# A change to a kernel

A Trainium2 kernel in raw Bass. Each change is traced through the code before it is run; then its result is given, and at the end why.

## The inputs

From the reference program:

~~~python
D_MODEL = 1024
BATCH = 1
SEQ = 256
DEPTH = 2
CHUNK = 64
Q_BLOCK = 128
NORM_EPS = 1e-6
N_MIXERS = 2
N_GDN_LAYERS = (DEPTH + 1) // 2
N_MLA_LAYERS = DEPTH // 2
GDN_K_HEADS = D_MODEL // 128
GDN_V_HEADS = 2 * GDN_K_HEADS
GDN_HEAD_K = 128
GDN_HEAD_V = 128
GDN_CONV = 4
GDN_KEY_DIM = GDN_K_HEADS * GDN_HEAD_K
GDN_VAL_DIM = GDN_V_HEADS * GDN_HEAD_V
GDN_CONV_DIM = 2 * GDN_KEY_DIM + GDN_VAL_DIM
GDN_IN_DIM = GDN_CONV_DIM + GDN_VAL_DIM + 2 * GDN_V_HEADS
MLA_HEADS = D_MODEL // 128
MLA_Q_RANK = 3 * D_MODEL // 8
MLA_KV_RANK = D_MODEL // 4
MLA_NOPE = 128
MLA_ROPE = 64
MLA_V = 128
MLA_IN_DIM = MLA_Q_RANK + MLA_KV_RANK + MLA_ROPE
ROPE_BASE = 10000.0
D_FF = -(-8 * D_MODEL // (3 * 256)) * 256
HEAD_DIM = 64
ROPE_THETA = 10000.0
BLOCK = 128
NEG_INF = -1e30
DA_HEADS = D_MODEL // (2 * HEAD_DIM)
DA_QK = DA_HEADS * 2 * HEAD_DIM
DA_V = DA_HEADS * 2 * HEAD_DIM
WINDOW = 128
SW_HEADS = D_MODEL // HEAD_DIM
SW_KV_HEADS = 4
SW_GROUP = SW_HEADS // SW_KV_HEADS
def setup_inputs(seed=0):
    out = dict(first_inputs(seed))
    for name, value in second_inputs(seed + 1).items():
        if name != "x":
            out[name + "_2"] = value
    return out
def setup_inputs(seed=0):
    import zlib
    import numpy as np
    out = dict(_drawn_inputs(seed))
    spreads = {}
    factors = {'gdn_out_norm': 2.866,
     'mla_q_norm': 8.0,
     'mla_kv_norm': 6.503,
     'ffn_norm_2': 3.323,
     'da_q_norm_2': 5.159,
     'da_k_norm_2': 5.117,
     'da_subln_2': 3.762,
     'kv_norm_2': 8.0,
     'k_norm_2': 8.0,
     'sw_q_norm_2': 8.0,
     'sw_sinks_2': 24.132}
    for name, (base, spread) in spreads.items():
        noise = np.random.default_rng([zlib.crc32(name.encode()), seed]).standard_normal(out[name].shape)
        drawn = base * np.exp(spread * noise) if base else spread * noise
        out[name] = __import__('jax').numpy.asarray(drawn.astype(out[name].dtype))
    for name, factor in factors.items():
        out[name] = (out[name] * factor).astype(out[name].dtype)
    return out
~~~

## The kernel

This version passes the check below. Parts that the changes do not touch are left out, as marked.

~~~python
from contextlib import ExitStack
import math
import concourse.bass as bass
from concourse import mybir
F32 = mybir.dt.float32
F32R = mybir.dt.float32r
I32 = mybir.dt.int32
BF16 = mybir.dt.bfloat16
ALU = mybir.AluOpType
ACT = mybir.ActivationFunctionType
AX_X = mybir.AxisListType.X
P = 128
SEQ = 256
T = SEQ // P
D = 1024
KC = D // P
DFF = 2816
FT = DFF // P
HALF = 512
CHUNK = 64
EPS = 1e-6
KH, VH, GD = 8, 16, 128
# ... lines 23 to 26 left out
GH = 4
GROUPS = VH // GH
GA = GH // 2
GROUP_TILES = 2 * GA + GH
LEVELS = 7
# ... lines 32 to 37 stand in the diff
LAT = QR + KVR + ROPE
HD = 64
DA_HEADS, SW_HEADS, SW_KV = 8, 16, 4
LAMBDA_INIT = 0.8 - 0.6 * math.exp(-0.3 * 0)
RING = 4
SPLIT = 6
# ... lines 44 to 75 left out
class Signals:
    def __init__(self, sem):
# ... lines 78 to 123 left out
        self.conv_done = sem("conv_done")
        self.silu_done = sem("silu_done")
        self.tap_done = sem("tap_done")
        self.z_silu = sem("z_silu")
# ... lines 128 to 146 left out
        self.at_ready = sem("at_ready")
        self.qk_ready = sem("qk_ready")
        self.keys_moved = sem("keys_moved")
        self.turned_stored = sem("turned_stored")
        self.images_stored = sem("images_stored")
        self.turned_loaded = sem("turned_loaded")
        self.inverse_loaded = sem("inverse_loaded")
        self.steps_summed = sem("steps_summed")
        self.p_psum = sem("p_psum")
        self.p_ready = sem("p_ready")
        self.q_psum = sem("q_psum")
        self.less_ready = sem("less_ready")
        self.w_psum = sem("w_psum")
        self.w_ready = sem("w_ready")
        self.r_psum = sem("r_psum")
# ... lines 162 to 170 left out
        self.qs_read = sem("qs_read")
        self.r_ready = sem("r_ready")
        self.vn1_ready = sem("vn1_ready")
# ... lines 174 to 209 left out
        self.first, self.nk, self.pieces = first, nk, nk
# ... lines 211 to 243 left out
def program(nc, a, out):
    with ExitStack() as ctx:
# ... lines 246 to 251 left out
        B = [psum[:, i * HALF:(i + 1) * HALF] for i in range(8)]
# ... lines 253 to 256 left out
        hT = sb("hT", 2 * KC * SEQ, F32R)[:, :].rearrange("p (a k n) -> p a k n", a=2, k=KC)
        with ExitStack() as under:
            arena = under.enter_context(nc.sbuf_tensor("arena", [P, 12288], F32))
        parts = sb("parts", 12288, F32R)
        work = sb("work", 11648)
# ... lines 262 to 327 left out
        def channel(i):
            g, j = divmod(i, GROUP_TILES)
            return (KH + GA * g + j, GA * g + j - GA, 2 * KH + GH * g + j - 2 * GA)[min(j // GA, 2)]
        tile_piece, z_piece = {}, {g: [] for g in range(GROUPS)}
        def add_tiles(first, past):
            for i in range(first, past):
                tile_piece[i] = add([piece(a["gdn_w_in"], 0, KC, channel(i) * P, P)])
# ... lines 335 to 347 stand in the diff
        a_ql = add(quarters(a["mla_w_in"], [(0, QR)]))
        a_kvup = add([piece(a["mla_w_kv_up"], k, 1, c * 1024, 1024) for c in range(2) for k in range(KVR // P)])
# ... lines 350 to 367 left out
        gd_z = [view(arena, 8192 + 2048 * (g % 2), T, GH * GD) for g in range(GROUPS)]
# ... lines 369 to 383 left out
        g_ats = [take(T, GH, P), sb("g_at1", T * GH * P)[:, :].rearrange("p (t h n) -> p t h n", t=T, h=GH)]
        g_vn, g_vd, g_s, g_r = (take(GH, GD) for _ in range(4))
        og_junk = view(work, w_at[0] - 2 * GH * GD, T, GH, GD)
        g_x = take(T, GH, P)
        g_y = take(T, GH, P)
        g_p = take(T, GH, P)
        def g_w(t):
            return g_vd.rearrange("p h n -> p (h n)")[:, t * SEQ:(t + 1) * SEQ].rearrange("p (h n) -> p h n", h=GH)
        free, beside = consts[:, MASKS_AT:MASKS_AT + 9 * P], vectors[:, FIRST_VECTORS:]
        n_upper, n_lower = UPPER * SUB, (SUB - UPPER) ** 2
        key_blocks = [[upper.rearrange("p (j n) -> p j n", n=SUB), lower.rearrange("p (j n) -> p j n", n=SUB - UPPER)]
# ... lines 395 to 405 left out
        def scratch_of(name):
            flat = nc.dram_tensor(name, (T * GH + 1, PER_MATRIX), F32, kind="Internal").ap()
# ... lines 408 to 412 left out
        keys_whole, keys_windows, keys_gaps = scratch_of("keys_scratch")
        key_windows = [keys_windows(UPPER, SUB), keys_windows(SUB - UPPER, SUB - UPPER, UPPER)]
        y_whole, y_windows, y_gaps = scratch_of("y_scratch")
        x_whole, x_windows, x_gaps = scratch_of("x_scratch")
        def matrices(v):
            return v.rearrange("p t h n -> p (t h) n")
# ... lines 419 to 475 left out
        def below(heads):
            return const("level")[:, 0:P].unsqueeze(1).to_broadcast([P, heads, P])
        def per_head(vec, n=GD):
            return vec.unsqueeze(2).to_broadcast([P, vec.shape[1], n])
        def by_head(flat):
            return flat.rearrange("p (h n) -> p h n", h=GH)
        def both(v):
            return v.rearrange("p t h n -> p (t h) n")
        def g_tile(g, t):
            return g * T + t + 1
        def later_blocks(v, first):
            return v[:, first * SUB:P] if len(v.shape) == 2 else v[:, :, first * SUB:P]
        def packed(flat, first):
            cols = P - first * SUB
            return flat[:, 0:GH * cols].rearrange("p (h n) -> p h n", h=GH)
# ... lines 491 to 525 left out
        def split_high(act, n):
# ... lines 527 to 568 left out
        def fill_bank(pe, call, n):
            bank = B[call.banks[n % len(call.banks)]]
# ... lines 571 to 581 left out
        def empty_bank(eng, call, n, odd):
            outs = call.fills[n][1]
            g = call.base + n
            bank = B[call.banks[n % len(call.banks)]]
# ... lines 586 to 603 left out
            for dst, col, n_cols, by in outs:
                src = bank[:, col:col + n_cols]
# ... lines 606 to 610 left out
        def empty_banks(eng, call, odd, first=0):
            for n in range(first, len(call.fills)):
                empty_bank(eng, call, n, odd)
        def pair_fills(source, dst, tiles, by=None):
# ... lines 615 to 643 left out
        def outputs_of(A, bank=6):
# ... lines 645 to 659 left out
        def rotate_gained(own, tt, src, dst, tables, steps=(0, 1, 2), read=None):
# ... lines 661 to 697 left out
        def rotate_chunk(own, tt, src, dst, pairs=halves_of, table=1):
# ... lines 699 to 707 left out
        block = ctx.enter_context(nc.Block())
        @block.sync
# ... lines 710 to 735 stand in the diff
                        sp.dma_start(slot[:, :, m * 256:(m + 1) * 256], src[:, :, m, :]).then_inc(w_ready[n % RING], 16)
                else:
                    sp.dma_start(slot, src).then_inc(w_ready[n % RING], 16)
            sp.wait_ge(s.out_ready, 1)
            sp.dma_start(out[0:P, :], x[:, 0, :]).then_inc(s.stored, 16)
            for h in range(2):
                sp.wait_ge(s.out_ready, 2 + h)
                sp.dma_start(out[P:2 * P, h * HALF:(h + 1) * HALF], x[:, 1, h * HALF:(h + 1) * HALF]).then_inc(s.stored, 16)
            sp.wait_ge(s.stored, 16 * 3)
        @block.tensor
        def _(pe):
# ... lines 747 to 764 left out
            def mm3(out, lhs, rhs, start, stop):
                mm(out, lhs[0], rhs[0], start=start, stop=False)
                mm(out, lhs[0], rhs[1], start=False, stop=False)
                return mm(out, lhs[1], rhs[0], start=False, stop=stop)
# ... lines 769 to 817 left out
            def projection(pr, src, k=None, ready=None, second=None, done=0):
# ... lines 819 to 829 left out
                for t in range(T):
# ... lines 831 to 833 left out
                    for n in range(pr.pieces - TAIL, pr.pieces):
# ... lines 835 to 837 left out
                        if t:
                            last.then_inc(s.piece_used, 1)
                            if k and n == pr.pieces - TAIL:
# ... lines 841 to 848 stand in the diff
                if first == 0:
                    if i == 6:
# ... lines 851 to 858 stand in the diff
                               [hT[:, b, k, :] for b in range(2)], k == 0, k == KC - 1)
                if past == KC:
                    last.then_inc(s.piece_used, 1)
            def z_quarter(g, r, tiles=range(T)):
                w = landed(pe, z_piece[g][r])
# ... lines 864 to 873 stand in the diff
            def beta_and_gate():
                w = landed(pe, a_ba)
                for k in range(KC):
                    if k % 2 == 0:
                        emptied(pe, tp_norm0.base + k // 2)
                    last = mm3(B[4][0:2 * VH, 0:SEQ], [w[b][:, k, :] for b in range(2)],
                               [hT[:, b, k, :] for b in range(2)], k == 0, k == KC - 1)
# ... lines 881 to 884 left out
            def turned_keys(g):
                if g:
                    pe.wait_ge(s.silu_done, 4 * g + 1)
                    pe.wait_ge(s.at_ready, g)
# ... lines 889 to 902 left out
            def gate_rows(g):
                pe.wait_ge(s.gl_ready, 1)
                if g:
                    pe.wait_ge(s.qk_ready, g)
                    pe.wait_ge(s.kq_sq, 2 * g + 2)
                for t in range(T):
                    for h in range(GH):
                        last = mm(B[(4 if g else 0) + t][:, h * P:(h + 1) * P],
                                  gl[:, t, g * GH + h:g * GH + h + 1].to_broadcast([P, P]), const("cum"), start=True, stop=True)
                last.then_inc(s.gb_psum, 1)
            def key_products(g):
                if g:
                    pe.wait_ge(s.diff_ready, g + 1)
                else:
                    pe.wait_ge(s.gcum_ready, 1)
                products_with(g, 4, 0)
            def query_products(g):
                pe.wait_ge(s.silu_done, 4 * g + 2)
                products_with(g, 5, GA)
# ... lines 922 to 939 left out
            def turned_outputs(g, bank):
                pe.wait_ge(s.og_ready, g + 1)
                if g < GROUPS - 1:
                    pe.wait_ge(s.vt_ready, 4 * min(g + 3, GROUPS))
# ... lines 944 to 951 left out
            def heads(bank, lhs, rhs, done):
                for h in range(GH):
                    last = mm(B[bank][:, h * P:(h + 1) * P], lhs(h), rhs(h), start=True, stop=True)
                last.then_inc(done, 1)
            def each_head(g, t, lhs, rhs, of_bank, done):
                for h in range(GH):
                    last = mm(of_bank(B[t])[:, h], lhs[:, t, h, :], rhs(t, h), start=True, stop=True)
                last.then_inc(done, 1)
            def crossed(g):
                pe.wait_ge(s.turned_loaded, 16 * (g + 1))
# ... lines 962 to 989 stand in the diff
                if t == 1:
                    last.then_inc(s.piece_used, 1)
            def output_piece(n):
                for t in range(T):
                    output_half(n, t)
            def outputs(b, n, t):
                return gd_oT[:, n // GH, b, n % GH, t * P:(t + 1) * P]
            def inverted(g, beside):
                crossed(g)
                beside(0)
                first_order(g)
# ... lines 1001 to 1008 stand in the diff
                pe.wait_ge(s.gy_ready, g_tile(g, 1))
                pe.wait_ge(s.vt_ready, 4 * g + 4)
                heads(0, lambda h: g_y[:, 0, h, :], lambda h: g_vt[:, 0, h, :], s.u_psum)
# ... lines 1012 to 1015 left out
                pe.wait_ge(s.qk_ready, g + 1)
# ... lines 1017 to 1025 left out
                pe.wait_ge(s.vn1_ready, g + 1)
                heads(3, lambda h: g_qks[g % 2][:, 1, h, :], lambda h: g_vn[:, h, :], s.o_psum)
            def group_0():
# ... lines 1029 to 1035 left out
                z_quarter(0, 1)
                gate_rows(1)
                tile(13)
                z_quarter(0, 2)
                key_products(1)
# ... lines 1041 to 1104 stand in the diff
                    return B[2 * (c % 2) + t]
                def part(c, r, t):
                    w = landed(pe, F.gu + 4 * c + r)
                    for j in range(2):
                        f = 2 * r + j
                        last = mm3(bank(c, t)[:, :], [hT[:, b, f, t * P:(t + 1) * P] for b in range(2)],
# ... lines 1111 to 1161 left out
            def attention(A, q, k, v, outs=None, ready=None, first_in=None, late=((2, 0), (3, 2)), beside=None, again=None, second=None,
# ... lines 1163 to 1214 left out
                def outputs_in(n):
# ... lines 1216 to 1263 left out
            def outputs_in(n):
                if n == 12:
# ... lines 1266 to 1272 stand in the diff
                for t in range(T):
                    for n in range(tiles):
# ... lines 1275 to 1376 left out
            outputs_in = attention(da_rounds,
# ... lines 1378 to 1420 left out
            outputs_in = attention(sw_rounds, sw_q, sw_k, lambda i, j, kt: w_v[:, kt, i // 2, :], tp_so,
# ... lines 1422 to 1425 left out
        def _(act):
# ... lines 1427 to 1436 left out
            def turned_high(k, t):
                for h in range(2):
                    if k in GAINED:
                        act.wait_ge(s.xg_ready, 4 * GAINED[k] + 2 * t + h + 1)
                        f(turned_tiles(hT, 0, t, h), quads(xg[:, t, h, :]), ACT.Copy).then_inc(s.h_hi, 1)
                    else:
                        act.wait_ge(s.xT_psum, 4 * TURN[k] + 2 * t + h + 1)
                        f(turned_tiles(hT, 0, t, h), quads(B[4 + 2 * t + h][:, :]), ACT.Copy).then_inc(s.h_hi, 1)
# ... lines 1445 to 1460 left out
            def projection(pr, k, done=0):
# ... lines 1462 to 1474 left out
            def ffn(F, k, after=None):
                at = F.f * GU * T
                def gate(c):
                    for t in range(T):
# ... lines 1479 to 1482 left out
                        f(sg[:, c % 2, t, :], B[2 * (c % 2) + t][:, 0:256], ACT.Silu, scale=rs[:, t:t + 1]).then_inc(s.ffn_sg, 1)
# ... lines 1484 to 1544 left out
            def tap(i):
                used(act, tile_piece[i])
                if i >= 4:
                    act.wait_ge(s.silu_done, (i - 4) // 2 + 1)
                f(cv[:, i % 4, :], tile_bank(i), ACT.Copy,
                  scale=cw[:, TAPS - 1, channel(i):channel(i) + 1]).then_inc(s.tap_done, 1)
            def tiles(*which):
                for i in which:
                    tap(i)
                for i in which:
                    split_high(act, tile_piece[i] + SPLIT)
            def silu(pair):
                act.wait_ge(s.conv_done, 2 * pair + 2)
                g, j = divmod(2 * pair, GROUP_TILES)
                f(qkvT[:, g, j:j + 2, :], cv[:, 2 * pair % 4:2 * pair % 4 + 2, :], ACT.Silu).then_inc(s.silu_done, 1)
# ... lines 1560 to 1575 left out
                squared(g, 1, range(T * GA)).then_inc(s.kq_sq, 1)
            def gate_diff(g):
# ... lines 1578 to 1585 stand in the diff
                        last = f(g_p[:, t, h, :], B[(4 if g else 0) + t][:, h * P:(h + 1) * P], ACT.Relu, scale=-1.0,
                                 bias=gcum[:, t, n:n + 1])
                last.then_inc(s.diff_ready, 1)
            def gate_exp(g):
                act.wait_ge(s.diff_ready, g + 1)
                f(both(g_p), both(g_p), ACT.Exp, scale=-1.0).then_inc(s.dexp_ready, 1)
            def copy_v(g):
                act.wait_ge(s.v_psum, g + 1)
                act.wait_ge(s.scales_ready, g + 1)
                for t in range(T):
                    for q in range(GA):
                        f(g_vt[:, t, 2 * q:2 * q + 2, :].rearrange("p h n -> p (h n)"), B[2 + t][:, q * SEQ:(q + 1) * SEQ], ACT.Copy,
                          scale=k_len[g % 2][:, t * GA + q:t * GA + q + 1]).then_inc(s.vt_ready, 1)
            def copy_w(g):
                for t in range(T):
                    act.wait_ge(s.w_psum, g_tile(g, t))
                    f(g_w(t).rearrange("p h n -> p (h n)"), B[t][:, 0:GH * P // 2], ACT.Copy).then_inc(s.w_ready, 1)
            def z_silu(g):
                used(act, z_piece[g][3])
# ... lines 1605 to 1611 stand in the diff
                    for h in range(GH):
                        last = f(og_junk[:, t, h, :], gd_o[g][:, t, h * GD:(h + 1) * GD], ACT.Square,
                                 accum_out=oss[g % 2][:, t * GH + h:t * GH + h + 1])
                last.then_inc(s.og_sq, 1)
            def outputs_high(g, bank):
# ... lines 1617 to 1658 left out
            def z_pieces(g, *which):
                for r in which:
                    split_high(act, z_piece[g][r] + SPLIT)
            def output_pieces(*which):
                for n in which:
                    split_high(act, a_gout.first + n + SPLIT)
# ... lines 1665 to 1679 left out
            gate_exp(1)
            tiles(13)
            silu(6)
            z_pieces(0, 2)
            tiles(14)
            z_pieces(0, 3)
# ... lines 1686 to 1765 stand in the diff
            rope_angles()
            ffn(ffns[0], 1, 2)
            def lengths(bank, first, cols, at):
                for t in range(T):
                    last = f(l_squares[:, t, first:first + cols], B[bank + t][:, 0:cols], ACT.Square, scale=rs[:, t:t + 1],
                             accum_out=lss[:, at + t:at + t + 1])
                last.then_inc(s.lss_done, 1)
            def normed(bank, first, cols, at, done):
                act.wait_ge(s.lss_ready, done)
# ... lines 1775 to 1777 left out
            def latents_high(tiles, done):
                act.wait_ge(s.latT_psum, done)
# ... lines 1780 to 1782 left out
            def keys_out(m):
                act.wait_ge(s.kvup_psum, m + 1)
                f(l_knT[:, 2 * m:2 * m + 2, :].rearrange("p h n -> p (h n)"), B[[6, 7, 2, 3][m]][:, :], ACT.Copy).then_inc(s.kn_ready, 1)
# ... lines 1786 to 1833 left out
            def root(done, c):
                act.wait_ge(s.hss_inv, done + 1)
                f(chunk_stat(c, 8), chunk_stat(c, 8), ACT.Sqrt).then_inc(s.hss_ready, 1)
            for n in range(24):
# ... lines 1838 to 1852 left out
                for t in range(T):
                    dst = groups(d_qk[:, :, c * HALF:(c + 1) * HALF], P)[:, t] if c < 4 else d_v[:, t, 4 * c - 16:4 * c - 12, 0:P]
                    f(dst, quads(banks[t][:, :]), ACT.Copy, scale=rs[:, t:t + 1]).then_inc(s.da_copied, 1)
            def output_squares(h):
                act.wait_ge(da_rounds.end, h + 1)
                for t in range(T):
                    at = 16 * (h // 4) + 4 * t + h % 4
                    last = f(da_sq[:, h, t, :], at_o[:, t, h * P:(h + 1) * P], ACT.Square, accum_out=hss[:, at:at + 1])
                last.then_inc(s.out_sq, 1)
# ... lines 1862 to 1922 left out
        def _(dve):
# ... lines 1924 to 1935 left out
            def residual(pr, t, done):
# ... lines 1937 to 1940 left out
                for h in range(2):
                    at = x[:, t, h * HALF:(h + 1) * HALF]
                    last = tt(at, B[4 + 2 * t + h][:, :], at, ALU.add)
                    if done == s.x_ready:
                        last.then_inc(done, 1)
                if done != s.x_ready:
                    last.then_inc(done, 1)
# ... lines 1948 to 2001 left out
            def projection(pr, k, done=0):
# ... lines 2003 to 2153 left out
            def conv(i):
                n = channel(i)
                bank, c = tile_bank(i), cv[:, i % 4, :]
                dve.wait_ge(s.tap_done, i + 1)
                for lag in range(1, TAPS):
                    last = stt(c[:, lag:SEQ], bank[:, 0:SEQ - lag], cw[:, TAPS - 1 - lag, n:n + 1], c[:, lag:SEQ], ALU.mult, ALU.add)
                    if lag < TAPS - 1:
                        own(last)
                        own.wait()
                last.then_inc(s.conv_done, 1)
            def tiles(*which):
                for i in which:
                    conv(i)
                for i in which:
                    split_low(dve, tile_piece[i] + SPLIT)
            def key_scales(g):
# ... lines 2170 to 2213 left out
            def gate_causal(g):
                dve.wait_ge(s.dexp_ready, g + 1)
                tt(both(g_p), both(g_p), const("incl").unsqueeze(1).to_broadcast([P, T * GH, P]), ALU.mult).then_inc(s.d_ready, 1)
            def key_products(g):
# ... lines 2218 to 2223 stand in the diff
                        last = stt(g_ats[g % 2][:, t, h, :], B[4][:, n * P:(n + 1) * P], minus_beta[g % 2][:, t * GH + h:t * GH + h + 1],
                                   g_p[:, t, h, :], ALU.mult, ALU.mult)
                last.then_inc(s.at_ready, 1)
            def query_products(g):
# ... lines 2228 to 2236 left out
                last.then_inc(s.qk_ready, 1)
            def gated(g):
                dve.wait_ge(s.z_silu, 2 * g + 2)
# ... lines 2240 to 2246 left out
            def outputs_low(g, bank):
                for q in range(GA):
                    dve.wait_ge(s.og_hi, GA * g + q + 1)
                    hi, lo = (gd_oT[:, g, b, 2 * q:2 * q + 2, :] for b in range(2))
                    stt(lo, pairs(B[bank + q][:, :]), gain("gdn_out_norm", 0), hi.bitcast(F32), ALU.mult, ALU.subtract).then_inc(s.og_lo, 1)
# ... lines 2252 to 2304 left out
            def z_pieces(g, *which):
                for r in which:
                    split_low(dve, z_piece[g][r] + SPLIT)
            def output_pieces(*which):
                for n in which:
                    split_low(dve, a_gout.first + n + SPLIT)
            def keys_made(g):
                gate_causal(g)
# ... lines 2313 to 2322 stand in the diff
                    yt = later_blocks(g_y[:, t, :, :], 1)
                    tt(yt, yt, packed(B[t], 1), ALU.add).then_inc(s.less_ready, 1)
            def inverse_ended(g):
                for t in range(T):
                    dve.wait_ge(s.r_psum, g_tile(g, t))
                    yt = later_blocks(g_y[:, t, :, :], 2)
                    tt(yt, yt, packed(B[t], 2), ALU.add).then_inc(s.gy_ready, 1)
# ... lines 2330 to 2334 left out
            def state_read(g):
                dve.wait_ge(s.ks_psum, g + 1)
                dve.wait_ge(s.vt_ready, 4 * g + 4)
                for h in range(GH):
                    last = stt(g_r[:, h, :], B[3][:, h * P:(h + 1) * P], neg_eg1[:, g * GH + h:g * GH + h + 1], g_vt[:, 1, h, :],
                               ALU.mult, ALU.add)
                last.then_inc(s.r_ready, 1)
                dve.wait_ge(s.qs_psum, g + 1)
                tt(g_vd, by_head(B[0][:, :]), per_head(eg1[:, g * GH:(g + 1) * GH]), ALU.mult).then_inc(s.qs_read, 1)
            def second_values(g):
                dve.wait_ge(s.u_psum, g * 2 + 2)
                tt(g_vn, by_head(B[1][:, :]), per_head(beta_of(g, 1)), ALU.mult).then_inc(s.vn1_ready, 1)
# ... lines 2347 to 2352 left out
            def second_out(g):
                dve.wait_ge(s.o_psum, g * 2 + 2)
                dve.wait_ge(s.qs_read, g + 1)
# ... lines 2356 to 2364 left out
            z_pieces(0, 1)
            tiles(13)
            keys_made(1)
            query_products(1)
            z_pieces(0, 2)
            tiles(14)
# ... lines 2371 to 2382 stand in the diff
            split_low(dve, tile_piece[20] + SPLIT)
# ... lines 2384 to 2467 stand in the diff
                dve.wait_ge(s.lss_done, done)
                own(ts(lss[:, at:at + T], lss[:, at:at + T], 1.0 / cols, EPS, ALU.mult, ALU.add))
# ... lines 2470 to 2473 left out
            def latents_low(tiles, done):
                dve.wait_ge(s.lat_hi, done)
# ... lines 2476 to 2658 left out
        def _(pool):
# ... lines 2660 to 2666 left out
            for whole in (x_whole, y_whole):
                pool.dma_start(whole, matrices(g_x)).then_inc(s.images_stored, 16)
            for between, behind in (keys_gaps, x_gaps, y_gaps):
                pool.dma_start(between, blank[0:T * GH + 1, 0:PER_MATRIX - P * P]).then_inc(s.images_stored, 16)
                pool.dma_start(behind, blank[:, 0:P]).then_inc(s.images_stored, 16)
            second_level = CONST["level"][0] + 5 * P
            pool.dma_start(inside, bass.AP(a["consts"].tensor, a["consts"].offset + second_level + SUB,
                                           [[0, P * SHARE // SUB], [SHARE, SUB // SHARE], [1, SUB]])).then_inc(s.images_stored, 16)
            pool.wait_ge(s.late_loaded, 16)
            tt(const("level")[:, 0:P], const("level")[:, 0:P], const("level")[:, P:2 * P], ALU.add).then_inc(s.steps_summed, 1)
            def units_in():
# ... lines 2678 to 2702 stand in the diff
                    own(tt(m, solved_rows[:, 0:rows, j:j + 1].to_broadcast([P, rows, later]),
                           row.to_broadcast([P, rows, later]), ALU.mult))
# ... lines 2705 to 2707 left out
            def images_out(g):
                within = inside.unsqueeze(1).to_broadcast([P, SHARE, SUB])
# ... lines 2710 to 2713 left out
                pool.dma_start(x_windows(SUB, SHARE), turned_rows).then_inc(s.turned_stored, 16)
# ... lines 2715 to 2718 left out
                pool.dma_start(y_windows(SHARE, SUB), kept_rows).then_inc(s.images_stored, 16)
            def images_in(g):
                pool.wait_ge(s.turned_stored, 16 * (g + 1))
# ... lines 2722 to 2731 stand in the diff
                if g < GROUPS - 1:
                    units_in()
                if g == 0:
                    images_in(0)
            images_in(GROUPS - 1)
# ... lines 2737 to 2837 left out
~~~

## The check

Each version is built for the chip and then run in the instruction-level simulator with its race detector on. The run must end, and the outputs must be finite and agree with the reference within bounds. A version can fail by a data race, a semaphore race, a deadlock, NaN or inf, wrong values, a read of memory that it has not written, or a refusal by the build. The simulator fills memory that was never written with NaN and refuses most reads of bytes that still belong to an earlier tile. The race detector takes semaphore waits and drains, with what follows from them, as order. Queue order serves between TensorE's matmuls and transposes, except in the row-tile case below; on another engine it does not order a compute instruction's write after an earlier compute instruction's read, whatever the distance. It also counts as data races, when nothing orders them, two engines on one PSUM bank and 32-partition quadrant, reads included; two matmuls from different row tiles of one tiling mode into one bank and quadrant; and two Pool instructions in which different Q7 cores both read or both write the same 16 partitions, the cores being counted from each operand's start partition. A wait on an engine's compute instruction covers its earlier compute instructions. Most reads of SBUF or PSUM bytes last written under another tensor's name are refused, padding included.

## Change 1, to the kernel above

~~~diff
--- before.py
+++ after.py
@@ -32,6 +32,8 @@
 SUB = 32
 SHARE = 8
 BLANKS = 9
+KEYS_STEP = 21
+BLOCKS_STEP = 29
 UPPER = 11
 LH, NOPE, ROPE = 8, 128, 64
 QR, KVR = 384, 256
@@ -335,13 +337,19 @@
         def add_z(g, first=0, past=4):
             for r in range(first, past):
                 z_piece[g].append(add([piece(a["gdn_w_in"], 2 * r, 2, QKV + g * HALF, HALF)]))
-        add_tiles(0, 2 * GROUP_TILES - 4)
-        for r in range(4):
-            add_z(0, r, r + 1)
-            add_tiles(2 * GROUP_TILES - 4 + r, 2 * GROUP_TILES - 3 + r)
-        for g, first, past in ((1, 16, 20), (2, 20, 30), (3, 30, 32)):
-            add_tiles(first, past)
-            add_z(g)
+        add_tiles(0, 12)
+        for i in range(12, 16):
+            add_z(0, i - 12, i - 11)
+            add_tiles(i, i + 1)
+        for i in range(16, 20):
+            add_z(1, i - 16, i - 15)
+            add_tiles(i, i + 1)
+        add_tiles(20, 24)
+        for i in range(24, 28):
+            add_z(2, i - 24, i - 23)
+            add_tiles(i, i + 1)
+        add_tiles(28, 32)
+        add_z(3)
         a_gout = add_projection(a["gdn_w_out"], VH)
         ffns = [add_ffn(0, a["ffn_w_gate_up"][0], a["ffn_w_down"][0])]
         a_kvl = add(quarters(a["mla_w_in"], [(QR, KVR + ROPE)]))
@@ -710,26 +718,9 @@
         def _(sp):
             for t in range(T):
                 sp.dma_start(x[:, t, :], a["x"][t * P:(t + 1) * P, :]).then_inc(s.x_loaded[t], 16)
-            def keys_out(g):
-                sp.wait_ge(s.at_ready, g + 1)
-                if g == 1:
-                    sp.wait_ge(s.images_stored, 16 * (BLANKS + 3))
-                sp.dma_start(keys_whole, matrices(g_ats[g % 2])).then_inc(s.keys_moved, 16)
-            def blocks_in(g):
-                sp.wait_ge(s.keys_moved, 48 * (g - 1) + 16)
-                if g > 1:
-                    sp.wait_ge(s.turned_stored, 16 * (g - 1))
-                for dst, src in zip(key_blocks[g % 2], key_windows):
-                    sp.dma_start(dst, src).then_inc(s.keys_moved, 16)
-            KEYS_BEFORE = {tile_piece[22]: 1, tile_piece[30]: 2, a_gout.first: 3}
-            BLOCKS_BEFORE = {tile_piece[24]: 1, z_piece[3][0]: 2, a_gout.first + 2: 3}
             for n, (k, cols, src) in enumerate(pieces):
                 if n >= RING:
                     sp.wait_ge(s.w_lo, n - RING + 1)
-                if n in KEYS_BEFORE:
-                    keys_out(KEYS_BEFORE[n])
-                if n in BLOCKS_BEFORE:
-                    blocks_in(BLOCKS_BEFORE[n])
                 slot = piece_slot(ring, n).rearrange("p (k n) -> p k n", k=k)
                 if len(src.shape) == 4:
                     for m in range(2):
@@ -841,8 +832,6 @@
                                 turn_x(k, 0)
                     if t == 0:
                         last.then_inc(s.sums, 1)
-            Z_BEFORE = {20: 1, 21: 1, 30: 2, 31: 2}
-            TILES_BEFORE = {1: 18, 2: 28, 3: 30}
             def tile(i, first=0, past=KC):
                 n = tile_piece[i]
                 w = [slot[:, :].rearrange("p (k n) -> p k n", k=KC) for slot in (w_high[n % SPLIT], w_low[n % SPLIT])]
@@ -851,8 +840,6 @@
                         pe.wait_ge(s.diff_ready, 1)
                     elif i >= 4:
                         pe.wait_ge(s.conv_done, {4: 2, 5: 2, 7: 5, 8: 6}.get(i, i - 1))
-                    if i in Z_BEFORE:
-                        pe.wait_ge(s.z_silu, 2 * Z_BEFORE[i] + i % 2 + 1)
                     pe.wait_ge(s.w_lo, n + 1)
                 for k in range(first, past):
                     last = mm3(tile_bank(i), [w[b][:, k, :] for b in range(2)],
@@ -864,10 +851,12 @@
                 if r == 0 and g == 0:
                     pe.wait_ge(s.mask_ready, 1)
                 for t in tiles:
-                    if r == 0 and g:
-                        pe.wait_ge(s.conv_done, TILES_BEFORE[g] + t + 1)
+                    if r == 0 and g == 1:
+                        pe.wait_ge(s.z_silu, t + 1)
+                    elif r == 0 and g:
+                        pe.wait_ge((s.qs_read, s.vn1_ready)[t], g - 1)
                     for j in range(2):
-                        last = mm3(B[(6 if g else 0) + t][:, :], [hT[:, b, 2 * r + j, t * P:(t + 1) * P] for b in range(2)],
+                        last = mm3(B[t][:, :], [hT[:, b, 2 * r + j, t * P:(t + 1) * P] for b in range(2)],
                                    [w[b][:, j, :] for b in range(2)], r + j == 0, 2 * r + j == KC - 1)
                 if T - 1 in tiles:
                     last.then_inc(s.piece_used, 1)
@@ -962,28 +951,27 @@
                 if g:
                     pe.wait_ge(s.qs_read, g)
                     pe.wait_ge(s.vn1_ready, g)
-                else:
-                    pe.wait_ge(s.z_silu, T)
+                pe.wait_ge(s.z_silu, T * min(g + 2, GROUPS))
                 for t in range(T):
                     each_head(g, t, g_ats[g % 2], lambda t, h: g_x[:, t, h, :], by_head, s.p_psum)
             def first_order(g):
                 pe.wait_ge(s.inverse_loaded, 16 * (g + 1))
                 for t in range(T):
                     pe.wait_ge(s.p_ready, g_tile(g, t))
-                    each_head(g, t, g_p, lambda t, h: later_blocks(g_y[:, t, h, :], 1), lambda bank: packed(bank, 1), s.q_psum)
+                    each_head(g, t, g_x, lambda t, h: later_blocks(g_y[:, t, h, :], 1), lambda bank: packed(bank, 1), s.q_psum)
             def second_order(g):
                 for t in range(T):
                     pe.wait_ge(s.less_ready, g_tile(g, t))
-                    each_head(g, t, g_p, lambda t, h: later_blocks(g_y[:, t, h, :], 2), lambda bank: packed(bank, 2), s.w_psum)
+                    each_head(g, t, g_x, lambda t, h: later_blocks(g_y[:, t, h, :], 2), lambda bank: packed(bank, 2), s.w_psum)
             def third_order(g):
                 for t in range(T):
                     pe.wait_ge(s.w_ready, g_tile(g, t))
-                    each_head(g, t, g_p, lambda t, h: g_w(t)[:, h, :], lambda bank: packed(bank, 2), s.r_psum)
+                    each_head(g, t, g_x, lambda t, h: g_w(t)[:, h, :], lambda bank: packed(bank, 2), s.r_psum)
             def output_half(n, t):
                 if n == 0 and t == 0:
                     pe.wait_ge(s.qk_ready, GROUPS)
                 if n == 0 and t == 1:
-                    pe.wait_ge(s.z_silu, 2 * GROUPS)
+                    pe.wait_ge(s.conv_done, GROUPS * GROUP_TILES)
                 if t == 0:
                     pe.wait_ge(s.og_lo, GA * (n // GH + 1))
                 last = projected(a_gout, outputs, n, t)
@@ -1001,8 +989,6 @@
                 beside(1)
                 second_order(g)
                 beside(2)
-                if g < GROUPS - 2:
-                    gate_rows(g + 2)
                 third_order(g)
                 beside(3)
             def recurred(g, beside):
@@ -1041,64 +1027,78 @@
                 query_products(1)
                 tile(14)
                 z_quarter(0, 3)
-                for i in range(15, 19):
-                    tile(i)
+                tile(15)
+                for r in range(3):
+                    z_quarter(1, r)
+                    tile(16 + r)
                 turned_keys(2)
+                z_quarter(1, 3)
                 tile(19)
+                crossed(0)
                 turned_queries(2)
-                for r in range(4):
-                    z_quarter(1, r)
-                inverted(0, lambda n: tile(20 + n // 2, 4 * (n % 2), 4 * (n % 2) + 4))
+                tile(20, 0, 4)
+                first_order(0)
+                gate_rows(2)
+                tile(20, 4, 8)
+                second_order(0)
+                tile(21, 0, 4)
+                third_order(0)
+                key_products(2)
+                tile(21, 4, 8)
                 recurred(0, beside_0)
             def beside_0(n):
-                if n < 2:
-                    tile(22, 4 * n, 4 * n + 4)
-                    if n == 1:
-                        key_products(2)
-                else:
-                    tile(23, 4 * n - 8, 4 * n - 4)
-                    if n == 2:
-                        query_products(2)
+                tile(22 + n // 2, 4 * (n % 2), 4 * (n % 2) + 4)
+                if n == 1:
+                    query_products(2)
             def group_1():
+                z_quarter(2, 0)
                 tile(24)
                 turned_v(1)
-                for i in range(25, 27):
-                    tile(i)
+                z_quarter(2, 1)
+                tile(25)
+                z_quarter(2, 2)
+                tile(26)
                 turned_keys(3)
+                z_quarter(2, 3)
                 tile(27)
-                tile(28)
+                crossed(1)
                 turned_queries(3)
-                tile(29)
-                inverted(1, lambda n: z_quarter(2, n // 2, range(n % 2, n % 2 + 1)))
+                tile(28, 0, 4)
+                first_order(1)
+                gate_rows(3)
+                tile(28, 4, 8)
+                second_order(1)
+                tile(29, 0, 4)
+                third_order(1)
+                key_products(3)
+                tile(29, 4, 8)
                 recurred(1, beside_1)
             def beside_1(n):
-                z_quarter(2, 2 + n // 2, range(n % 2, n % 2 + 1))
+                tile(30 + n // 2, 4 * (n % 2), 4 * (n % 2) + 4)
                 if n == 1:
-                    key_products(3)
-                elif n == 2:
                     query_products(3)
             def group_2():
-                tile(30)
+                z_quarter(3, 0)
+                z_quarter(3, 1)
                 turned_v(2)
-                tile(31)
-                z_quarter(3, 0)
+                z_quarter(3, 2)
                 turned_outputs(0, 2)
-                z_quarter(3, 1)
-                inverted(2, lambda n: z_quarter(3, 2 + n // 2, range(n % 2, n % 2 + 1)))
-                recurred(2, lambda n: output_half(n // 2, n % 2))
+                z_quarter(3, 3)
+                output_piece(0)
+                inverted(2, lambda n: None if n == 2 else output_half(1 + n // 3, n % 3))
+                recurred(2, lambda n: None if n == 3 else output_half(2 + (n + 1) // 2, (n + 1) % 2))
             def group_3():
-                output_piece(2)
                 turned_v(3)
-                output_piece(3)
                 turned_outputs(1, 2)
                 output_piece(4)
+                output_piece(5)
                 inverted(3, beside_3)
-                recurred(3, lambda n: output_half(6 + n // 2, n % 2))
+                recurred(3, lambda n: output_half(7 + n // 2, n % 2))
             def beside_3(n):
                 if n == 3:
                     turned_outputs(2, 2)
-                else:
-                    output_half(5, n) if n < 2 else None
+                elif n < 2:
+                    output_half(6, n)
             def ffn(F, k, after=None):
                 at = F.f * GU * T
                 def bank(c, t):
@@ -1266,7 +1266,7 @@
                     turned_outputs(GROUPS - 1, 0)
                 if n in (12, 14):
                     pe.wait_ge(s.og_lo, GA * (GROUPS - 1) + n // 2 - 5)
-            projection(a_gout, outputs, 1, outputs_in, done=8)
+            projection(a_gout, outputs, 1, outputs_in, done=9)
             ffn(ffns[0], 1, 2)
             def turned_latents(to, first, tiles, done):
                 pe.wait_ge(s.latn_ready, done)
@@ -1578,8 +1578,6 @@
                 act.wait_ge(s.gb_psum, g + 1)
                 if g:
                     act.wait_ge(s.qk_ready, g)
-                if g > 1:
-                    act.wait_ge(s.r_psum, g_tile(g - 2, 1))
                 for t in range(T):
                     for h in range(GH):
                         n = g * GH + h
@@ -1605,7 +1603,7 @@
                 for t in range(T):
                     if g > 1:
                         act.wait_ge(s.og_ready, g - 1)
-                    f(gd_z[g][:, t, :], B[(6 if g else 0) + t][:, :], ACT.Silu).then_inc(s.z_silu, 1)
+                    f(gd_z[g][:, t, :], B[t][:, :], ACT.Silu).then_inc(s.z_silu, 1)
             def output_squares(g):
                 act.wait_ge(s.g_end, g + 1)
                 for t in range(T):
@@ -1686,80 +1684,86 @@
             z_silu(0)
             tiles(15)
             silu(7)
+            z_pieces(1, 0)
             tiles(16)
             copy_v(0)
+            z_pieces(1, 1)
             tiles(17)
             silu(8)
+            z_pieces(1, 2)
             tiles(18)
             squared_keys(2)
+            z_pieces(1, 3)
+            z_silu(1)
             tiles(19)
             silu(9)
             squared_queries(2)
-            z_pieces(1, 0, 1, 2, 3)
-            z_silu(1)
-            tiles(20)
+            tap(20)
             copy_w(0)
             gate_diff(2)
+            gate_exp(2)
+            split_high(act, tile_piece[20] + SPLIT)
             tap(21)
             state_copied(0)
             split_high(act, tile_piece[21] + SPLIT)
             silu(10)
-            gate_exp(2)
             tiles(22)
             tiles(23)
             silu(11)
+            z_pieces(2, 0)
             output_squares(0)
             tiles(24)
+            z_pieces(2, 1)
+            copy_v(1)
             tiles(25)
             silu(12)
-            copy_v(1)
+            z_pieces(2, 2)
             tiles(26)
             squared_keys(3)
+            z_pieces(2, 3)
+            z_silu(2)
             tiles(27)
             silu(13)
-            tiles(28)
             squared_queries(3)
-            tiles(29)
-            silu(14)
-            z_pieces(2, 0)
+            tap(28)
             copy_w(1)
             gate_diff(3)
-            z_pieces(2, 1)
+            gate_exp(3)
+            split_high(act, tile_piece[28] + SPLIT)
+            tap(29)
             state_copied(1)
-            gate_exp(3)
-            z_pieces(2, 2, 3)
-            z_silu(2)
-            output_squares(1)
+            split_high(act, tile_piece[29] + SPLIT)
+            silu(14)
             tiles(30)
-            copy_v(2)
             tiles(31)
             silu(15)
-            z_pieces(3, 0)
+            output_squares(1)
+            z_pieces(3, 0, 1)
+            copy_v(2)
+            z_pieces(3, 2)
             outputs_high(0, 2)
-            z_pieces(3, 1, 2)
-            copy_w(2)
             z_pieces(3, 3)
             z_silu(3)
             output_pieces(0)
+            copy_w(2)
+            output_pieces(1)
             state_copied(2)
-            output_pieces(1)
+            output_pieces(2, 3)
+            copy_v(3)
             output_squares(2)
-            output_pieces(2)
-            copy_v(3)
-            output_pieces(3)
             outputs_high(1, 2)
-            output_pieces(4)
+            output_pieces(4, 5)
             copy_w(3)
-            output_pieces(5)
+            output_pieces(6)
             outputs_high(2, 2)
             state_copied(3)
-            output_pieces(6, 7)
-            act.wait_ge(s.images_stored, 16 * (GROUPS + BLANKS + 3))
+            output_pieces(7, 8)
+            act.wait_ge(s.images_stored, 16 * (GROUPS + BLANKS))
             masks = CONST["mask_mla"][0]
             act.dma_start(consts[:, MASKS_AT:N_HELD - 32], a["consts"][:, masks:N_CONST - 32]).then_inc(s.late_loaded, 16)
             act.dma_start(vectors[:, FIRST_VECTORS:], a["vectors"][FIRST_VECTORS:].partition_broadcast(P)).then_inc(s.late_loaded, 16)
             output_squares(GROUPS - 1)
-            output_pieces(8, 9)
+            output_pieces(9)
             outputs_high(GROUPS - 1, 0)
             output_pieces(10, 11)
             projection(a_gout, 1, 12)
@@ -2218,6 +2222,8 @@
                 dve.wait_ge(s.products, 2 * g + 1)
                 dve.wait_ge(s.d_ready, g + 1)
                 dve.wait_ge(s.beta_ready, g + 1)
+                if g > 1:
+                    dve.wait_ge(s.p_psum, g_tile(g - 2, 1))
                 for t in range(T):
                     for h in range(GH):
                         n = t * GA + h // 2
@@ -2313,10 +2319,9 @@
                 key_scales(g)
                 key_products(g)
             def first_crossed(g):
-                dve.wait_ge(s.qk_ready, min(g + 2, GROUPS))
                 for t in range(T):
                     dve.wait_ge(s.p_psum, g_tile(g, t))
-                    tt(g_p[:, t, :, :], by_head(B[t][:, :]), below(GH), ALU.mult).then_inc(s.p_ready, 1)
+                    tt(g_x[:, t, :, :], by_head(B[t][:, :]), below(GH), ALU.mult).then_inc(s.p_ready, 1)
             def first_added(g):
                 for t in range(T):
                     dve.wait_ge(s.q_psum, g_tile(g, t))
@@ -2371,12 +2376,12 @@
             z_pieces(0, 3)
             tiles(15)
             first_scales()
-            tiles(16)
-            tiles(17)
-            tiles(18)
+            for r in range(3):
+                z_pieces(1, r)
+                tiles(16 + r)
+            z_pieces(1, 3)
             tiles(19)
             key_scales(2)
-            z_pieces(1, 0, 1, 2, 3)
             first_crossed(0)
             conv(20)
             first_added(0)
@@ -2384,84 +2389,88 @@
             inverse_ended(0)
             conv(21)
             first_values(0)
+            gate_causal(2)
+            state_read(0)
             split_low(dve, tile_piece[21] + SPLIT)
-            state_read(0)
             conv(22)
             second_values(0)
-            gate_causal(2)
             key_products(2)
-            split_low(dve, tile_piece[22] + SPLIT)
             first_out(0)
             second_out(0)
+            split_low(dve, tile_piece[22] + SPLIT)
+            query_products(2)
             conv(23)
-            query_products(2)
             split_low(dve, tile_piece[23] + SPLIT)
+            z_pieces(2, 0)
             tiles(24)
             both_scales(0)
-            conv(25)
+            z_pieces(2, 1)
+            tiles(25)
             gated(0)
-            split_low(dve, tile_piece[25] + SPLIT)
+            z_pieces(2, 2)
             tiles(26)
+            key_scales(3)
+            z_pieces(2, 3)
             tiles(27)
-            key_scales(3)
-            tiles(28)
-            tiles(29)
             first_crossed(1)
-            z_pieces(2, 0)
+            conv(28)
             first_added(1)
+            split_low(dve, tile_piece[28] + SPLIT)
             inverse_ended(1)
-            z_pieces(2, 1)
+            conv(29)
             first_values(1)
+            gate_causal(3)
             state_read(1)
-            z_pieces(2, 2)
+            split_low(dve, tile_piece[29] + SPLIT)
+            conv(30)
             second_values(1)
-            gate_causal(3)
             key_products(3)
             first_out(1)
             second_out(1)
-            z_pieces(2, 3)
+            split_low(dve, tile_piece[30] + SPLIT)
             query_products(3)
-            tiles(30)
+            conv(31)
+            split_low(dve, tile_piece[31] + SPLIT)
+            z_pieces(3, 0)
             both_scales(1)
-            tiles(31)
+            z_pieces(3, 1)
             gated(1)
-            z_pieces(3, 0)
+            z_pieces(3, 2)
             outputs_low(0, 2)
-            z_pieces(3, 1)
+            z_pieces(3, 3)
+            output_pieces(0)
             first_crossed(2)
-            z_pieces(3, 2)
             first_added(2)
+            output_pieces(1)
             inverse_ended(2)
-            z_pieces(3, 3)
             first_values(2)
+            output_pieces(2)
             state_read(2)
-            output_pieces(0)
             second_values(2)
+            output_pieces(3)
             first_out(2)
             second_out(2)
-            output_pieces(1)
             output_scales(2)
-            output_pieces(2)
             gated(2)
-            output_pieces(3)
             outputs_low(1, 2)
-            output_pieces(4)
+            output_pieces(4, 5)
             first_crossed(3)
             first_added(3)
-            output_pieces(5)
+            output_pieces(6)
             inverse_ended(3)
             outputs_low(2, 2)
             first_values(3)
+            output_pieces(7)
             state_read(3)
-            output_pieces(6)
             second_values(3)
-            output_pieces(7)
+            output_pieces(8)
             first_out(3)
             second_out(3)
             output_scales(GROUPS - 1)
             gated(GROUPS - 1)
+            output_pieces(9)
             outputs_low(GROUPS - 1, 0)
-            output_pieces(8, 9, 10, 11)
+            output_pieces(10, 11)
             projection(a_gout, 1, 12)
             ffn(ffns[0], 1, 2)
             def latent_roots(at, cols, done):
@@ -2678,25 +2687,26 @@
                 own(gp.memset(solved, 0.0))
                 own.wait()
                 own(gp.memset(solved[:, 0:SHARE * SUB:SUB + 1], 1.0))
-            def first_keys():
-                pool.wait_ge(s.images_stored, 16 * BLANKS)
-                pool.wait_ge(s.at_ready, 1)
-                pool.dma_start(keys_whole, matrices(g_ats[0])).then_inc(s.images_stored, 16)
-                pool.wait_ge(s.images_stored, 16 * (BLANKS + 1))
-                for dst, src in zip(key_blocks[0], key_windows):
-                    pool.dma_start(dst, src).then_inc(s.images_stored, 16)
+            def keys_out(g):
+                pool.wait_ge(s.at_ready, g + 1)
+                pool.dma_start(keys_whole, matrices(g_ats[g % 2])).then_inc(s.keys_moved, 16)
+            def blocks_in(g):
+                pool.wait_ge(s.keys_moved, 48 * g + 16)
+                for dst, src in zip(key_blocks[g % 2], key_windows):
+                    pool.dma_start(dst, src).then_inc(s.keys_moved, 16)
             def blocks_inverted(g):
                 upper, lower = key_blocks[g % 2]
-                if g:
-                    pool.wait_ge(s.keys_moved, 48 * g)
-                else:
-                    pool.wait_ge(s.images_stored, 16 * (BLANKS + 3))
+                pool.wait_ge(s.keys_moved, 48 * (g + 1))
                 own.wait()
                 own(copy(solved_rows[:, 0:1, 1:SUB], upper[:, 0:1, 1:SUB]))
                 own.wait()
                 for j in range(1, SUB - 1):
-                    if g > 1 and j == SHARE:
+                    if g and j == SHARE:
                         images_in(g - 1)
+                    if g < GROUPS - 1 and j == KEYS_STEP:
+                        keys_out(g + 1)
+                    if g < GROUPS - 1 and j == BLOCKS_STEP:
+                        blocks_in(g + 1)
                     rows, later = min(j + 1, SHARE), SUB - 1 - j
                     row = upper[:, j:j + 1, j + 1:SUB] if j < UPPER else lower[:, j - UPPER:j - UPPER + 1, j - UPPER + 1:SUB - UPPER]
                     m = block_step[:, 0:rows * later].rearrange("p (m n) -> p m n", n=later)
@@ -2722,10 +2732,12 @@
                 if g:
                     pool.wait_ge(s.u_psum, 2 * g)
                 pool.dma_start(matrices(g_x), x_whole).then_inc(s.turned_loaded, 16)
-                pool.wait_ge(s.images_stored, 16 * (g + 1) + 16 * (BLANKS + 3))
+                pool.wait_ge(s.images_stored, 16 * (g + 1) + 16 * BLANKS)
                 pool.dma_start(matrices(g_y), y_whole).then_inc(s.inverse_loaded, 16)
             units_in()
-            first_keys()
+            pool.wait_ge(s.images_stored, 16 * BLANKS)
+            keys_out(0)
+            blocks_in(0)
             for g in range(GROUPS):
                 blocks_inverted(g)
                 images_out(g)
~~~

### Trace

1. Hunks in order.
 - Constants: KEYS_STEP 21, BLOCKS_STEP 29.
 - Piece order: z quarters interleaved with tiles 16–19 and 24–27.
 - SP: the key DMAs leave this queue.
 - PE: the waits in `tile` and `z_quarter` change; all z products use banks 0 and 1; `crossed` waits on `z_silu`; the inversion steps take `g_x` as lhs instead of `g_p`; group schedules and output halves move (`done=9`).
 - ACT: the `r_psum` wait is dropped in `gate_diff`; `z_silu` reads B[t]; order changes; the `images_stored` total changes.
 - DVE: `key_products` waits on `p_psum`; `first_crossed` writes `g_x`; order changes.
 - Pool: takes the key DMAs on `keys_moved`; `images_in(g - 1)` is now guarded by `if g and j == SHARE`; the `images_stored` offset drops by 3.

2. Piece order. PE consumes z1_0, 16, z1_1, 17, z1_2, 18, z1_3, 19, 20–23, z2_0, 24, ..., z2_3, 27, 28–31, z3_0–3. ACT and DVE split in that order too. The list built by `add_z`/`add_tiles` is identical, so each `w_lo` count names the intended piece.

3. Banks 0 and 1 for z. Is B[0] still being read when `z_quarter(1, 0)` starts? It waits `z_silu` 1 for t=0 and 2 for t=1, the two reads of group 0's z. For g=2 it waits `qs_read` 1 and `vn1_ready` 1, the reads `tt(g_vd, by_head(B[0]...` and `tt(g_vn, by_head(B[1]...`. `crossed(0)` then waits `z_silu` 4, `crossed(1)` 6, `crossed(2)` 8 and `crossed(3)` 8. ACT issues `z_silu(1)` before `tap(20)`, and it needs only z1_3, which PE runs before `crossed(0)`. No cycle there.

4. Banks 4 to 7. `gate_rows(2)` waits `qk_ready` 2 and `kq_sq` 6; `squared_queries(2)` precedes `tap(20)` on ACT, so the half tile after `gate_rows(2)` does not block it. `key_products(2)` waits `diff_ready` 3, after ACT has read banks 4 and 5. `output_half(0, 1)` now waits `conv_done` 32, the last readers of the tile banks.

5. `g_ats` reuse. DVE `key_products(2)` rewrites `g_ats[0]` after `p_psum` 2, the second `crossed(0)` product. That product follows `turned_loaded`, which Pool issues after waiting on `keys_moved` for key set 0, so the DMA read of `g_ats[0]` is ordered too. Group 3 does the same with `p_psum` 4.

6. Output halves. Group 2 runs piece 0, then (1,0), (1,1), (2,0) in `inverted`, and (2,1), (3,0), (3,1) in `recurred`. Group 3 runs 4, 5, 6, then 7 and 8; `done=9` agrees. DVE now has `output_pieces(7)` before `state_read(3)`, which needs half (7,1) from `beside(1)`. The place of that call in `recurred` is among left-out lines; nothing printed shows a cycle.

7. Pool key counts. `keys_out(0)` gives 16 and the two block loads give 48; `blocks_inverted(0)` waits 48. At step 21 `keys_out(1)` brings 64; `blocks_in(1)` waits 48·1+16 = 64 at step 29 and leads to 96; `blocks_inverted(1)` waits 96. Group 3 ends at 192. `images_stored` has 2+6+1 = 9 blanks, plus one y store per group; the offsets without the 3 agree.

8. `first_crossed` writing `g_x`. Is `g_x[:, t]` overwritten while PE still reads it? DVE waits `p_psum` for that t first, and `first_order` waits `p_ready`. With one load per group, the next load waits `u_psum` 2g, after `third_order`. So the in-place use rests on exactly one `images_in` per group.

9. How many times does each `images_in` run? In the old text, the step-8 call has `if g > 1`, giving `images_in(1)` in g=2 and `images_in(2)` in g=3. The loop tail has `if g == 0: images_in(0)`, and `images_in(GROUPS - 1)` follows the loop: 0, 1, 2, 3 once each. The new guard is `if g and j == SHARE: images_in(g - 1)`. For g=1, j=8 that is `images_in(0)`. The last hunk ends at context line `images_out(g)`, so the tail lines `if g == 0:` / `images_in(0)` remain. The sequence becomes 0, 0, 1, 2, 3.

10. What does the second `images_in(0)` wait for? `turned_stored` 16 is already met, `if g:` skips the `u_psum` wait, and `images_stored` 16·1+16·9 is already met. So it issues `pool.dma_start(matrices(g_x), x_whole)` again with no wait on `turned_loaded`, `p_psum` or `u_psum`. Could another Pool wait order it? Between the two calls Pool waits `keys_moved` 96, whose key DMA depends on `at_ready` 2; DVE raises that in `key_products(1)`, before `first_crossed(0)`. Nothing reaches back from `crossed(0)`.

11. The second load of `g_x` is therefore unordered against the first load of the same bytes (the Trainium skill's DMA page says that sharing a queue or engine does not order two DMAs; only the completion semaphore does), against PE's reads in `crossed(0)`, `first_order(0)` and later, and against DVE's `tt(g_x[:, t, :, :], ...)`. The second load of `g_y` collides likewise with `first_added(0)`. These accesses are unordered on every schedule.

12. The counts shift as well. After two loads `turned_loaded` is 32, so `crossed(1)` passes its `16 * (g + 1)` = 32 on group 0's images. `inverse_loaded` shifts the same way. Both loads may also feed PE's wait for 16, so that wait has two possible suppliers; these come on top of the overlapping writes.

13. Ranking: the duplicated `images_in(0)` is certain. Its data accesses come before the semaphore increments at completion, and before any wrong output. A data race on `g_x` is the forecast, with the ambiguous `turned_loaded` counts as the second candidate and stale group 1 values behind them.

Verdict before the run: it fails with a data race (chance of passing: 4 in 100).

### Result

The version failed with a data race.

~~~text
RaceCondition: Single-core race (core 0)
WRITE(work) without proper synchronization with prior op READ(work) which is PE instruction #708, but this WRITE is only synchronized with PE instructions through #495. The current op is SDMA packets on SWDGE queue 0 (qPoolDynamic) engines 0,1,2,3,4,5,6,7,8,9,10,11,12,13,14,15 (#19 on engine 0).
Prior Instruction I-1837 :  PE Matmult wait:S[z_silu]>=4 out=[dt.float32@psum_set:[[4096, 128], [1, 128]]] in=[dt.float32@work_set+7168:[[11648, 128], [1, 128]], dt.float32@work_set+4096:[[11648, 128], [1, 128]]] start_tensor_calc=True stop_tensor_calc=True tile_size=(128, 128) tile_position=(0, 0) 
Current Instruction I-14560 :  PL DMACopy wait:S[turned_stored]>=16 out=[dt.float32@work_set+7168:[[11648, 128], [128, 8], [1, 128]]] in=[dt.float32@x_scratch_set:[[128, 128], [16512, 8], [1, 128]]] queue=qPoolDynamic mode=Copy oob_is_err=True cce_op=AluOpType.bypass single_packet=False ant_dge_precooked=False  update:S[turned_loaded]+=16
~~~

## Trying a fix

Steps 9 to 11 found it: I-14560 (`turned_stored` >= 16) is the second `images_in(0)`, overwriting `g_x` at `work_set+7168`, which PE #708 reads in `crossed(0)` (`z_silu` >= 4). The tail call must go; the new guard already supplies group 0's load.

~~~diff
--- before.py
+++ after.py
@@ -2744,6 +2744,4 @@
                 if g < GROUPS - 1:
                     units_in()
-                if g == 0:
-                    images_in(0)
             images_in(GROUPS - 1)
             own(copy(posf, posi[:, :]))
~~~

`images_in` now runs once for each of 0, 1, 2 and 3, so `turned_loaded` and `inverse_loaded` rise by 16 per group as PE counts them. Group 0's load moves to step 8 of `blocks_inverted(1)`, before `keys_out(2)` waits for `at_ready` 3, so no cycle arises there. Groups 1 and 2 already load in that position. The remaining risk is a second fault hidden behind this race, in the reordered output pieces or the left-out parts of `recurred`. Chance of passing: 85 in 100.

The patched version passed the check.

The run confirms that the duplicated load was the fault and that the reordered schedule ends with the right values; the patched version was not run on a chip. The patch cures the fault, and the new guard stays. The tail call was not the only one that could go: the old guard `g > 1` beside the tail call would also leave one load per group. What it gives up is the early issue of group 0's load: that load now follows the wait for `keys_moved` 96 and the first seven steps of `blocks_inverted(1)`. No second place shows the same slip.

## Why change 1 failed

Each group's image load has to be issued once, because its `u_psum` wait, for 2g, covers the readers of the groups before it and never those of its own group; for group 0, which has no group before it, `if g:` leaves the wait out. Before the change the guard `g > 1`, the tail call and the call after the loop divided the groups between them, so group 0's load was issued once, before PE's first read of `g_x`.

A chip would be exposed too: the code gives no wait between the second load and PE's reads for group 0 or `first_crossed(0)`'s in-place write of `g_x`. The damage itself was not run.

The trace in hindsight. Steps 9 and 10 decided it, and both hold: the double `images_in(0)` and the absent waits. Step 11 holds also for the two loads against each other: Pool's wait for `keys_moved` 96 between them covers the key DMAs, not the first load, and sharing a queue does not order one write after another.

Step 6 left a doubt that rested on left-out lines of `recurred`; the patched version has the same calls and ends, so that doubt closes. The shifted counts of step 12 are gone in the patched version, since they came from the same duplicate.

To carry over. When a guard on a call inside a loop body is loosened, list every other call site and write out the argument sequence; a call made twice with the same argument repeats its DMA with waits that are already met.
